# A change to a kernel

A Trainium2 kernel in Tile. Each change is traced through the code before it is run; then its result is given, and at the end why.

## The inputs

From the reference program:

~~~python
D_MODEL = 2048
BATCH = 1
SEQ = 256
DEPTH = 1
MEM_LEN = 256
EPS = 1e-6
GLA_HEADS = 4
GLA_DK = 128
GLA_DV = 256
GLA_WIDTH = GLA_HEADS * GLA_DV
GLA_KWIDTH = GLA_HEADS * GLA_DK
GLA_CHUNK = 64
GK_RANK = 16
GK_NORMALIZER = 16.0
FOX_HEADS = 8
FOX_DH = 64
FOX_WIDTH = FOX_HEADS * FOX_DH
FOX_BLOCK = 128
FORGET_BIAS_INIT = 3.0
MEM_HEADS = 4
MEM_DH = 128
MEM_WIDTH = MEM_HEADS * MEM_DH
N_BRANCH = 3
MIX_WIDTH = GLA_WIDTH + FOX_WIDTH + MEM_WIDTH
IN_SIZES = (
    GLA_KWIDTH, GLA_KWIDTH, GLA_WIDTH, GLA_WIDTH, GK_RANK,
    FOX_WIDTH, FOX_WIDTH, FOX_WIDTH, FOX_HEADS, FOX_WIDTH,
    MEM_WIDTH, MEM_WIDTH,
    N_BRANCH * D_MODEL,
)
IN_COLS = int(sum(IN_SIZES))
IN_OFFSETS = tuple(int(v) for v in np.cumsum(IN_SIZES)[:-1])
BRANCH_ROWS = (0, GLA_WIDTH, GLA_WIDTH + FOX_WIDTH, MIX_WIDTH)
kernel_name = "hybrid_gla_fox_mem_gated_merge"
_drawn_inputs = setup_inputs
def setup_inputs(seed: int = 0) -> dict:
    key = jax.random.key(seed)
    ks = jax.random.split(key, 16)
    f32 = jnp.float32
    x = jax.random.normal(ks[0], (BATCH, SEQ, D_MODEL), f32)
    mem = jax.random.normal(ks[1], (BATCH, MEM_LEN, D_MODEL), f32)
    norm_gain = 1.0 + 0.02 * jax.random.normal(ks[2], (DEPTH, D_MODEL), f32)
    w_in = jax.random.normal(ks[3], (DEPTH, D_MODEL, IN_COLS), f32) * D_MODEL ** -0.5
    w_gk_up = jax.random.normal(ks[4], (DEPTH, GK_RANK, GLA_KWIDTH), f32) * GK_RANK ** -0.5
    b_gk = 0.1 * jax.random.normal(ks[5], (DEPTH, GLA_KWIDTH), f32)
    gla_norm_gain = 1.0 + 0.02 * jax.random.normal(ks[6], (DEPTH, GLA_DV), f32)
    b_f = FORGET_BIAS_INIT + 0.1 * jax.random.normal(ks[7], (DEPTH, FOX_HEADS), f32)
    mem_norm_gain = 1.0 + 0.02 * jax.random.normal(ks[8], (DEPTH, D_MODEL), f32)
    w_mem_kv = jax.random.normal(ks[9], (DEPTH, D_MODEL, 2 * MEM_WIDTH), f32) * D_MODEL ** -0.5
    kb = jax.random.split(ks[10], 3)
    w_branch = jnp.concatenate([
        jax.random.normal(kb[0], (DEPTH, GLA_WIDTH, D_MODEL), f32) * GLA_WIDTH ** -0.5,
        jax.random.normal(kb[1], (DEPTH, FOX_WIDTH, D_MODEL), f32) * FOX_WIDTH ** -0.5,
        jax.random.normal(kb[2], (DEPTH, MEM_WIDTH, D_MODEL), f32) * MEM_WIDTH ** -0.5,
    ], axis=1)
    w_out = jax.random.normal(ks[11], (DEPTH, D_MODEL, D_MODEL), f32) * D_MODEL ** -0.5
    final_gain = 1.0 + 0.02 * jax.random.normal(ks[12], (D_MODEL,), f32)
    return {"x": x, "mem": mem, "norm_gain": norm_gain, "w_in": w_in, "w_gk_up": w_gk_up,
            "b_gk": b_gk, "gla_norm_gain": gla_norm_gain, "b_f": b_f,
            "mem_norm_gain": mem_norm_gain, "w_mem_kv": w_mem_kv, "w_branch": w_branch,
            "w_out": w_out, "final_gain": final_gain}
def setup_inputs(seed=0):
    import zlib
    import numpy as np
    out = dict(_drawn_inputs(seed))
    spreads = {}
    factors = {'norm_gain': 4.143,
     'b_gk': 4.278,
     'gla_norm_gain': 32.192,
     'b_f': 64.0,
     'mem_norm_gain': 8.0,
     'final_gain': 8.414}
    for name, (base, spread) in spreads.items():
        noise = np.random.default_rng([zlib.crc32(name.encode()), seed]).standard_normal(out[name].shape)
        drawn = base * np.exp(spread * noise) if base else spread * noise
        out[name] = __import__('jax').numpy.asarray(drawn.astype(out[name].dtype))
    for name, factor in factors.items():
        out[name] = (out[name] * factor).astype(out[name].dtype)
    return out
~~~

## The kernel

This version passes the check below. Parts that the changes do not touch are left out, as marked.

~~~python
import math
from contextlib import ExitStack
import numpy as np
import concourse.bass as bass
import concourse.tile as tile
from concourse import mybir
from concourse._compat import with_exitstack
F32 = mybir.dt.float32
F32R = mybir.dt.float32r
AF = mybir.ActivationFunctionType
ALU = mybir.AluOpType
AX = mybir.AxisListType
P = 128
S = 256
NT = S // P
D = 2048
KT = D // P
NB = 512
EPS = 1e-6
OFF = {}
_o = 0
for _n, _w in (
    ("gq", 512), ("gk", 512), ("gv", 1024), ("ggate", 1024), ("gdown", 16),
    ("fq", 512), ("fk", 512), ("fv", 512), ("flogit", 8), ("fgate", 512),
    ("mq", 512), ("mgate", 512), ("merge", 3 * D),
):
    OFF[_n] = _o
    _o += _w
IN_COLS = int(_o)
ORDER = [("in", OFF["gq"]), ("in", OFF["gk"]), ("in", OFF["gv"]), ("in", OFF["gv"] + NB),
         ("in", OFF["fq"]), ("in", OFF["fk"]), ("in", OFF["fv"]),
         ("kv", 0), ("kv", NB), ("in", OFF["mq"]),
         ("in", OFF["ggate"]), ("in", OFF["ggate"] + NB), ("in", OFF["fgate"]), ("in", OFF["mgate"])]
for _n in range(4):
    ORDER += [("in", OFF["merge"] + _b * D + _n * NB) for _b in range(3)]
    ORDER.append(("br", _n * NB))
ORDER += [("out", _n * NB) for _n in range(4)]
C_GAIN, C_MGAIN, C_BGK, C_GLAG, C_BF, C_N = 0, 16, 32, 36, 38, 39
QS = 128 ** -0.5
N_WARM = 7
STEPS = (32, 8, 2)
Q_OFF = (0, 96, 160)
Q_N = 192
BR_KT = (range(0, 8), range(8, 12), range(12, 16))
@with_exitstack
def body(ctx, tc, xw, memT, xn, memn, wall, wsm, wup, cst, fgain, out):
    nc = tc.nc
    MM = nc.tensor.matmul
    cpool = ctx.enter_context(tc.tile_pool(name="cpool", bufs=1))
    wpool = ctx.enter_context(tc.tile_pool(name="wpool", bufs=4))
    hpool = ctx.enter_context(tc.tile_pool(name="hpool", bufs=1))
    apool = ctx.enter_context(tc.tile_pool(name="apool", bufs=14))
    bpool = ctx.enter_context(tc.tile_pool(name="bpool", bufs=8))
    spool = ctx.enter_context(tc.tile_pool(name="spool", bufs=2))
    ps_acc = ctx.enter_context(tc.tile_pool(name="ps_acc", bufs=4, space=bass.MemoryType.PSUM))
    ps_att = ctx.enter_context(tc.tile_pool(name="ps_att", bufs=4, space=bass.MemoryType.PSUM))
    ctx.enter_context(tc.manual_schedule())
    uid = [0]
    def nm(s):
        uid[0] += 1
        return f"{s}{uid[0]}"
    def a4(shape, dt=F32):
        return apool.tile(shape, dt, tag="a4", name=nm("a"))
    def a2(shape, dt=F32):
        return bpool.tile(shape, dt, tag="a2", name=nm("b"))
    def acc():
        return ps_acc.tile([P, NB], F32, tag="acc", name=nm("acc"))
    def att():
        return ps_att.tile([P, NB], F32, tag="att", name=nm("att"))
    class Lane(list):
        skip = 0
        def pull(self):
            if self.skip > 0:
                self.skip -= 1
                return
            while self:
                try:
                    self.skip = (next(self[0]) or 1) - 1
                    return
                except StopIteration:
                    self.pop(0)
        def drain(self):
            while self:
                for _ in self[0]:
                    pass
                self.pop(0)
            self.skip = 0
    post, side, main = Lane(), Lane(), Lane()
    def gap(n):
        yield n
    def pull():
        post.pull()
        side.pull()
        main.pull()
    def split_w(src, hi, lo, cast=nc.scalar.copy):
        cast(hi, src)
        nc.vector.tensor_tensor(out=lo, in0=src, in1=hi.bitcast(F32), op=ALU.subtract)
    N_STREAM = len(ORDER) - 1
    raws, parts, last_w = {}, {}, {}
    done = [0, 0, 0]
    def whole(q):
        if q not in last_w:
            last_w[q] = tuple(hpool.tile([P, 4, NB], F32R, tag=f"{t}12_{q}", name=nm("last")) for t in "xm")
        return last_w[q]
    def w_load(upto):
        while done[0] <= min(upto, 4 * N_STREAM + 1):
            i, q = divmod(done[0], 4)
            if i == N_STREAM:
                q += 2
            if i:
                raws[done[0]] = wpool.tile([P, 4, NB], F32, tag="raw", name=nm("raw"), bufs=3)
                nc.sync.dma_start(raws[done[0]], wall[i - 1, :, 4 * q:4 * q + 4, :])
            done[0] += 1
    def w_cast(upto):
        while done[1] <= min(upto, 8 * N_STREAM + 3):
# ... lines 116 to 121 left out
            else:
                hi = wpool.tile([P, 2, NB], F32R, tag="hi", name=nm("hi"))
            if q < 4:
                lo = wpool.tile([P, 2, NB], F32R, tag="lo", name=nm("lo"))
                first_piece(q, s, hi, lo)
                done[2] += 1
                parts[n] = [hi, lo]
                if n == 7:
                    w_load(6)
            else:
                nc.scalar.copy(hi, raws[q][:, 2 * s:2 * s + 2, :])
                parts[n] = [hi]
    def w_sub(upto):
        while done[2] <= min(upto, 8 * N_STREAM + 3):
# ... lines 136 to 138 left out
            if n >= 8 * N_STREAM:
                lo = whole(q - 4 * N_STREAM + 2)[1][:, 2 * s:2 * s + 2, :]
            else:
                lo = wpool.tile([P, 2, NB], F32R, tag="lo", name=nm("lo"))
            nc.vector.tensor_tensor(out=lo, in0=raws[q][:, 2 * s:2 * s + 2, :], in1=parts[n][0].bitcast(F32),
                                    op=ALU.subtract)
            parts[n].append(lo)
            if s == 1:
                w_load(q + 3)
    nblk = [0]
    def w_block():
        i = nblk[0]
        nblk[0] += 1
        return i
    def w_kts(i, group=1):
        for p in range(8):
            n = 8 * i + p
            if p % group == 0:
                w_cast(n + 3)
            if group == 1:
                w_sub(n + 2)
            hi, lo = parts.pop(n)
            for k in range(2):
                yield 2 * p + k, hi[:, k, :], lo[:, k, :]
    def h_of(h, kt):
        return h[kt // 4][:, kt % 4]
    def natural(h, kts, wsrc):
        ps = [acc() for _ in range(NT)]
        first, last = kts[0], kts[-1]
        for kt, hi, lo in wsrc:
            hk = h_of(h, kt)
            for t in range(NT):
                h1 = hk[:, 0, t * P:(t + 1) * P]
                h2 = hk[:, 1, t * P:(t + 1) * P]
                MM(ps[t], lhsT=h1, rhs=hi, start=(kt == first), stop=False)
                MM(ps[t], lhsT=h1, rhs=lo, start=False, stop=False)
                MM(ps[t], lhsT=h2, rhs=hi, start=False, stop=(kt == last))
            pull()
        return ps
    def transposed(h, i, r, bank=acc, group=4):
        ps = [None] * 4
        held = []
        def copy(c):
            nc.scalar.copy(r[:, c, :], ps[c][:, S:])
        def add(c):
            nc.vector.tensor_tensor(out=r[:, c, :], in0=ps[c][:, :S], in1=r[:, c, :], op=ALU.add)
        for kt, hi, lo in w_kts(i, group // 2 or 1):
# ... lines 186 to 188 left out
            def high(c):
                if ps[c] is None:
                    ps[c] = bank()
                for kt, hi, lo in held:
                    MM(ps[c], lhsT=hi[:, c * P:(c + 1) * P], rhs=h_of(h, kt).rearrange("p a s -> p (a s)"),
                       start=(kt == 0), stop=False, skip_group_check=True)
            def low(c):
                for kt, hi, lo in held:
                    MM(ps[c][:, :S], lhsT=lo[:, c * P:(c + 1) * P], rhs=h_of(h, kt)[:, 0, :], start=False,
                       stop=(kt == KT - 1), skip_group_check=True)
# ... lines 199 to 220 left out
        def last():
            yield 1
            for c in rest:
                if c + 1 < 4:
                    copy(c + 1)
                add(c)
                yield 1
        post.append(last())
    def rsqrt(r, m4, n):
        p = spool.tile([P, n], F32, tag="nw_p", name=nm("nwp"))
        u = spool.tile([P, n], F32, tag="nw_u", name=nm("nwu"))
        nc.scalar.activation(p, m4, AF.Ln)
        nc.scalar.activation(p, p, AF.Exp, scale=-0.5)
        yield 3
        nc.vector.tensor_tensor(out=u, in0=p, in1=p, op=ALU.mult)
        nc.vector.scalar_tensor_tensor(out=u, in0=u, scalar=-1.0, in1=m4, op0=ALU.mult, op1=ALU.mult)
        nc.vector.scalar_tensor_tensor(out=r, in0=u, scalar=3.0, in1=p, op0=ALU.add, op1=ALU.mult)
    def rms_of(src, col, stage):
        ssq = spool.tile([P, NT, 2], F32, tag="ssq", name=nm("ssq"))
        held = []
        for wait in (5, 2):
            t = len(held) // 2
            for c in range(2):
                held.append(stage())
                nc.sync.dma_start(held[-1], src[:, t, c * 1024:(c + 1) * 1024])
            yield wait
        for i, raw in enumerate(held):
            nc.scalar.activation(raw, raw, AF.Square, accum_out=ssq[:, i // 2, i % 2:i % 2 + 1])
            yield (1, 4, 1, 1)[i]
        ms = spool.tile([P, NT], F32, tag="ms", name=nm("ms"))
        nc.vector.tensor_tensor(out=ms, in0=ssq[:, :, 0], in1=ssq[:, :, 1], op=ALU.add)
        nc.vector.tensor_scalar(ms, ms, 4.0 / D, 4 * EPS, ALU.mult, ALU.add)
        yield from rsqrt(col, ms, NT)
    def row_of(col, row, wait=2):
        dg = a2([P, NT, P])
        for t in range(NT):
            nc.vector.tensor_scalar(dg[:, t, :], ident, col[:, t:t + 1], None, ALU.mult)
        yield wait
        ps = att()
        MM(ps[:, :S], lhsT=ones, rhs=dg.rearrange("p t s -> p (t s)"), start=True, stop=True)
        yield 1
        nc.scalar.copy(row, ps[:, :S])
        yield 1
    cs = cpool.tile([P, C_N], F32, name="cs")
    nc.scalar.dma_start(cs, cst)
    warm = cpool.tile([P, 1], F32, name="warm")
    nc.gpsimd.memset(warm, 1.0)
    x12 = []
    nc.scalar.preload_act_table_set("natural_log_exp_and_others")
    ident = cpool.tile([P, P], F32, name="ident")
    ones = cpool.tile([P, P], F32, name="ones")
    nc.vector.memset(ones, 1.0)
    nc.gpsimd.affine_select(out=ident, in_=ones, pattern=[[-1, P]],
                            compare_op=ALU.is_equal, fill=0.0, base=0,
                            channel_multiplier=1)
    warm_ps = att()
    for _ in range(N_WARM):
        MM(warm_ps[:, :P], lhsT=ones, rhs=ones, start=True, stop=True)
    def high_x(h, raw, k, gc):
        nc.scalar.activation(h[:, k, 0, :], raw, AF.Copy, scale=gc)
    def low_x(h, raw, k, gc):
        nc.vector.scalar_tensor_tensor(out=h[:, k, 1, :], in0=raw, scalar=gc,
                                       in1=h[:, k, 0, :].bitcast(F32), op0=ALU.mult, op1=ALU.subtract)
    def new_h(tag, g):
        return hpool.tile([P, 4, 2, S], F32R, tag=f"{tag}{g}", name=nm(tag))
    m12 = []
    def split_mem(g, raw):
        for k in range(5):
            if k < 4:
                high_x(m12[g], raw[:, k, :], k, cs[:, C_MGAIN + 4 * g + k:C_MGAIN + 4 * g + k + 1])
            if k:
                low_x(m12[g], raw[:, k - 1, :], k - 1, cs[:, C_MGAIN + 4 * g + k - 1:C_MGAIN + 4 * g + k])
            yield 2
    def load_mem():
        for g in range(4):
            m12.append(new_h("m12_", g))
            raw = a4([P, 4, S])
            nc.sync.dma_start(raw, memT[:, 4 * g:4 * g + 4, :])
            yield 3
            if g:
                yield from split_mem(g - 1, old)
            old = raw
        yield 1
        yield from split_mem(3, old)
    def first_piece(g, s, hi, lo):
# ... lines 306 to 308 left out
        both = hpool.tile([P, 8 * S], F32, tag=f"m12_{p % 4}", name=nm("xw"))
        both = both[:, :6 * S].rearrange("p (k c) -> p k c", k=2)
        step = 1 if g < 2 else 2
        for k in range(0, 2, step):
            ks, kts = slice(k, k + step), slice(2 * p + k, 2 * p + k + step)
            cut = (0, S, 2 * S, 3 * S) if kts.start == 0 else (0, 3 * S)
            for a, b in zip(cut, cut[1:]):
                nc.sync.dma_start(both[:, ks, a:b], xw[:, kts, a:b])
            for j in range(k, k + step):
                kt = 2 * p + j
                high_x(x12[g], both[:, j, :S], kt % 4, cs[:, C_GAIN + kt:C_GAIN + kt + 1])
                low_x(x12[g], both[:, j, :S], kt % 4, cs[:, C_GAIN + kt:C_GAIN + kt + 1])
                for a in ((0, S) if kt == 0 else (0,)):
                    sl = slice(a, S if kt == 0 and a == 0 else NB)
                    split_w(both[:, j, S + sl.start:S + sl.stop], hi[:, j, sl], lo[:, j, sl])
        if (g, s) == (2, 1):
            nc.sync.dma_start(wsr, wsm)
            nc.sync.dma_start(w3r, wup)
    zs = []
    wsr = cpool.tile([P, KT, 24], F32, name="wsr")
    w3r = a2([96, 512])
    w3 = cpool.tile([96, 512], F32R, name="w3")
    sm = cpool.tile([64, S], F32, name="sm")
    def small():
        for g in range(2):
            z0 = a4([P, 8, P], F32)
            nc.gpsimd.memset(z0, 0.0)
            ws = a4([P, 8, P], F32R)
            nc.gpsimd.tensor_copy(ws, z0)
            zs.append(ws)
        yield 15
        for g in range(2):
            ws, wr = zs[g], wsr[:, 8 * g:8 * g + 8, :]
            for (a, b, wdt) in ((0, 0, 16), (32, 16, 8)):
                nc.vector.tensor_copy(ws[:, :, a:a + wdt], wr[:, :, b:b + wdt])
                nc.vector.tensor_tensor(out=ws[:, :, 64 + a:64 + a + wdt], in0=wr[:, :, b:b + wdt],
                                        in1=ws[:, :, a:a + wdt].bitcast(F32), op=ALU.subtract)
                yield 1
        nc.scalar.copy(w3, w3r)
        nc.vector.tensor_tensor(out=w3[32:64], in0=w3r[32:64], in1=w3[32:64].bitcast(F32), op=ALU.subtract)
        yield 2
        sp = att()
        for kt in range(KT):
            MM(sp, lhsT=zs[kt // 8][:, kt % 8, :], rhs=h_of(x12, kt).rearrange("p a s -> p (a s)"),
               start=(kt == 0), stop=(kt == KT - 1))
            if kt % 4 == 3:
                yield 1
        nc.scalar.copy(sm, sp[0:64, S:])
        nc.vector.tensor_tensor(out=sm, in0=sp[0:64, :S], in1=sm, op=ALU.add)
        nc.vector.tensor_tensor(out=sm, in0=sp[64:128, :S], in1=sm, op=ALU.add)
        yield 1
    xcol = cpool.tile([P, NT], F32, name="xcol")
    xrow = cpool.tile([P, S], F32, name="xrow")
    mcol = cpool.tile([P, NT], F32, name="mcol")
    mrow = cpool.tile([P, S], F32, name="mrow")
    G = {}
    def scale_T(r, row, by=1.0):
        nc.vector.scalar_tensor_tensor(out=r, in0=r, scalar=by, in1=row.unsqueeze(1).to_broadcast([P, 4, S]),
                                       op0=ALU.mult, op1=ALU.mult)
    def proj_T(h, *then):
        r = a4([P, 4, S])
        transposed(h, w_block(), r)
        for t in then:
            post.append(t(r))
        return r
    def scaled(row, by=1.0):
        def then(r):
            yield 1
            scale_T(r, row(), by)
        return then
    def proj_N(h, col):
        ps = natural(h, range(KT), w_kts(w_block()))
        r = a4([P, NT, NB])
        def evac():
            for t in range(NT):
                nc.scalar.activation(r[:, t, :], ps[t], AF.Copy, scale=col[:, t:t + 1])
                yield 1
        post.append(evac())
        return r
    gmask = cpool.tile([P, len(STEPS), Q_N], F32, name="gmask")
    gpair = cpool.tile([P, 64], F32, name="gpair")
    dpool = ctx.enter_context(tc.tile_pool(name="dpool", bufs=1, space=bass.MemoryType.DRAM))
    drow = dpool.tile([1, 8 * S], F32, name="drow")
    def make_masks():
        nc.gpsimd.memset(gmask, 1.0)
        for li, s in enumerate(STEPS):
            for b in range(3):
                w, nb = (3 - b) * s, 32 // s
                mk_ = gmask[:, li, Q_OFF[b]:Q_OFF[b] + nb * w].rearrange("p (b s) -> p b s", s=w)
                nc.gpsimd.affine_select(out=mk_, in_=mk_, pattern=[[-4 * s, nb], [0, w]],
                                        compare_op=ALU.is_ge, fill=0.0, base=-b * s, channel_multiplier=1)
                nc.gpsimd.affine_select(out=mk_, in_=mk_, pattern=[[4 * s, nb], [0, w]],
                                        compare_op=ALU.is_ge, fill=0.0, base=(b + 1) * s - 1, channel_multiplier=-1)
        nc.gpsimd.affine_select(out=gpair, in_=ones[:, :64], pattern=[[-2, 64]], compare_op=ALU.is_equal,
                                fill=0.0, base=0, channel_multiplier=1)
    def scale_first():
        yield from rms_of(xn, xcol, lambda: a4([P, 1024]))
        yield from row_of(xcol, xrow)
        nc.vector.tensor_tensor(out=sm, in0=sm, in1=xrow[0:64], op=ALU.mult)
        scale_T(G["q"], xrow, QS)
        yield 1
        G["row"] = xrow
    def log_sigmoid(*args):
        for dst, u, tmp in args:
            nc.scalar.activation(tmp, u, AF.Abs)
        for dst, u, tmp in args:
            nc.scalar.activation(tmp, tmp, AF.Exp, scale=-1.0)
        yield 3
        nc.scalar.preload_act_table_set("natural_log")
        for dst, u, tmp in args:
            nc.scalar.activation(tmp, tmp, AF.Ln, bias=1.0)
        nc.scalar.preload_act_table_set("natural_log_exp_and_others")
        yield 3
        for dst, u, tmp in args:
            nc.vector.scalar_tensor_tensor(out=dst, in0=u, scalar=0.0, in1=tmp,
                                           op0=ALU.min, op1=ALU.subtract)
        yield 1
    def gla_decay():
# ... lines 427 to 429 left out
        fc = G["fc"] = cpool.tile([64, 2, S], F32, name="fc")
        z3 = a2([96, S], F32R)
        nc.scalar.copy(z3[0:32], sm[0:32])
        nc.scalar.copy(z3[32:64], sm[0:32])
        nc.vector.tensor_tensor(out=z3[64:96], in0=sm[0:32], in1=z3[0:32].bitcast(F32), op=ALU.subtract)
        yield 2
        for c in range(2):
            ps = att()
            for j in range(2):
                h = 2 * c + j
                MM(ps[:, j * S:(j + 1) * S], lhsT=w3[:, h * P:(h + 1) * P], rhs=z3,
                   start=True, stop=True)
            yield 1
            for j in range(2):
                h = 2 * c + j
                nc.vector.tensor_scalar(gu[:, h, :], ps[:, j * S:(j + 1) * S],
                                        cs[:, C_BGK + h:C_BGK + h + 1], None, ALU.add)
        nc.vector.tensor_scalar(fl, fl, cs[32:40, C_BF:C_BF + 1], None, ALU.add)
        yield 1
        one = a4([P, 4, S])
        nc.gpsimd.memset(one, 1.0)
        nc.gpsimd.memset(one.rearrange("p h (t i) -> p h t i", t=2)[:, :, :, 0:1], 0.0)
        yield from log_sigmoid((gu, gu, gt), (fc[32:40, 1, :], fl, fc[32:40, 0, :]))
        gB = a4([P, 1024])
        for c in range(2):
            nc.vector.tensor_tensor_scan(out=gB[:, c * 512:(c + 1) * 512],
                                         data0=one[:, 2 * c:2 * c + 2].rearrange("p h s -> p (h s)"),
                                         data1=gu[:, 2 * c:2 * c + 2].rearrange("p h s -> p (h s)"),
                                         initial=0.0, op0=ALU.mult, op1=ALU.add)
            yield 1
        G["B"] = gB
    def fox_decay():
        fc = G["fc"]
        nc.vector.tensor_tensor_scan(out=fc[32:40, 0, :], data0=ones[32:40, 0:1].to_broadcast([8, S]),
                                     data1=fc[32:40, 1, :], initial=0.0, op0=ALU.mult, op1=ALU.add)
        nc.vector.tensor_scalar(fc[32:40, 1, :], fc[32:40, 0, :], -1.0, None, ALU.mult)
        nc.sync.dma_start(drow.rearrange("o (h s) -> (o h) s", h=8), fc[32:40, 1, :])
        yield 2
    def fox_masks():
        first = a4([P, 8, P])
        second = [a4([P, 4, S]) for _ in range(2)]
        rows = drow.rearrange("o (h s) -> o h s", h=8)
        nc.sync.dma_start(first, rows[:, :, :P].to_broadcast([P, 8, P]))
        for g in range(2):
            nc.sync.dma_start(second[g], rows[:, 4 * g:4 * g + 4, :].to_broadcast([P, 4, S]))
        for tri in (first, second[0][:, :, P:], second[1][:, :, P:]):
            nc.gpsimd.affine_select(out=tri, in_=tri, pattern=[[0, tri.shape[1]], [-1, P]], compare_op=ALU.is_ge,
                                    fill=-1e30, base=0, channel_multiplier=1)
        G["fmask"] = lambda h, t: second[h // 4][:, h % 4, :] if t else first[:, h, :]
        yield 1
    def gla_scores():
        gB, gq, gk = G["B"], G["q"], G["k"]
        gqf, gkf = gq.rearrange("p h s -> p (h s)"), gk.rearrange("p h s -> p (h s)")
        B4 = gB.rearrange("p (h t i) -> p h t i", h=4, t=2)
        def blocks(x, half, s):
            return x[:, 512 * half:512 * half + 512].rearrange("p (b s) -> p b s", s=s)
        def of_q(Q, b, s):
            w = (3 - b) * s
            return Q[:, :, Q_OFF[b]:Q_OFF[b] + 32 * (3 - b)].rearrange("p e (b s) -> p e b s", s=w)
        def later(x, half, b, s):
            v = blocks(x, half, 4 * s)[:, :, (b + 1) * s:]
            return v.rearrange("p (e b) s -> p e b s", e=4)
        def prep_keys(s):
            E = a4([P, 1024])
            Bv = gB.rearrange("p (b s) -> p b s", s=s)
            nc.vector.tensor_tensor(out=E.rearrange("p (b s) -> p b s", s=s),
                                    in0=Bv[:, :, s - 1:s].to_broadcast([P, 1024 // s, s]), in1=Bv,
                                    op=ALU.subtract)
            return E
        def prep_queries(s, half):
            Q = a4([P, 4, Q_N])
            for b in range(3):
                w, nb = (3 - b) * s, 32 // s
                end = blocks(gB, half, 4 * s)[:, :, (b + 1) * s - 1:(b + 1) * s]
                nc.vector.tensor_tensor(
                    out=of_q(Q, b, s), in0=later(gB, half, b, s),
                    in1=end.rearrange("p (e b) s -> p e b s", e=4).to_broadcast([P, 4, nb, w]),
                    op=ALU.subtract)
            return Q
        def times_q(Q, s, half):
            for b in range(3):
                nc.vector.tensor_tensor(out=of_q(Q, b, s), in0=of_q(Q, b, s),
                                        in1=later(gqf, half, b, s), op=ALU.mult)
        def pick(v, u):
            return v[:, :, u].rearrange("p (e b) -> p e b", e=4)
        def prep_pairs(half):
            Q = a4([P, 4, Q_N])
            Bh = blocks(gB, half, 2)
            nc.vector.tensor_tensor(out=Q[:, :, :64], in0=pick(Bh, 1), in1=pick(Bh, 0), op=ALU.subtract)
            nc.scalar.copy(Q[:, :, 64:], gqf[:, 512 * half:512 * half + 512].rearrange(
                "p (e i) -> p e i", e=4))
            return Q
        def times_odd(Q, half):
            nc.vector.tensor_tensor(out=Q[:, :, :64], in0=Q[:, :, :64],
                                    in1=pick(blocks(gqf, half, 2), 1), op=ALU.mult)
        gA = G["A"] = a4([P, 8, P])
        nc.gpsimd.memset(gA, 0.0)
        U32 = mybir.dt.uint32
        cd = a4([P, 4, 2, P])
        nc.vector.tensor_tensor(out=cd[:, :, 0, :], in0=B4[:, :, 0, P - 1:P].to_broadcast([P, 4, P]),
                                in1=B4[:, :, 0, :], op=ALU.subtract)
        yield 2
        nc.scalar.activation(cd[:, :, 0, :], cd[:, :, 0, :], AF.Exp, scale=1.0 / 16)
        nc.scalar.activation(cd[:, :, 1, :], B4[:, :, 1, :], AF.Exp, scale=1.0 / 16)
        yield 3
        nc.vector.tensor_tensor(out=cd[:, :, 0, :], in0=cd[:, :, 0, :], in1=gk[:, :, :P], op=ALU.mult)
        nc.vector.tensor_tensor(out=cd[:, :, 1, :], in0=cd[:, :, 1, :], in1=gq[:, :, P:], op=ALU.mult)
        yield 2
        ps = att()
        for h in range(4):
            MM(ps[:, h * P:(h + 1) * P], lhsT=cd[:, h, 0, :], rhs=cd[:, h, 1, :], start=True, stop=True)
        yield 1
        gX = G["X"] = a2([P, 4, P])
        nc.scalar.copy(gX, ps.rearrange("p (a b) -> p a b", a=4))
        yield from fox_decay()
        for li in range(len(STEPS) + 1):
            s = STEPS[li] if li < len(STEPS) else None
            Qs = []
            if s:
                E = prep_keys(s)
                yield 2
                nc.scalar.activation(E, E, AF.Exp, scale=1.0 / 16)
                Qs.append(prep_queries(s, 0))
                yield 2
                nc.vector.tensor_tensor(out=E, in0=E, in1=gkf, op=ALU.mult)
                nc.scalar.activation(Qs[0], Qs[0], AF.Exp, scale=1.0 / 16)
                yield 2
                Qs.append(prep_queries(s, 1))
                yield 2
                nc.scalar.activation(Qs[1], Qs[1], AF.Exp, scale=1.0 / 16)
                times_q(Qs[0], s, 0)
                yield 2
                times_q(Qs[1], s, 1)
                yield 2
            else:
                E = gkf
                for half in range(2):
                    Qs.append(prep_pairs(half))
                yield 2
                for half in range(2):
                    odd = Qs[half][:, :, :64]
                    nc.scalar.activation(odd, odd, AF.Exp, scale=1.0 / 16)
                yield 2
                for half in range(2):
                    times_odd(Qs[half], half)
                yield 2
            for c in range(4):
                ps = att()[:, :2 * Q_N].rearrange("p (a b) -> p a b", a=2)
                for j in range(2):
                    e = 2 * c + j
                    MM(ps[:, j, :], lhsT=E[:, e * P:(e + 1) * P], rhs=Qs[c // 2][:, e % 4, :],
                       start=True, stop=True)
                A2 = gA[:, 2 * c:2 * c + 2, :]
                if s:
                    places = [(A2.rearrange("p a (b s) -> p a b s", s=4 * s)[:, :, :, (b + 1) * s:],
                               gmask[:, li, Q_OFF[b]:Q_OFF[b] + 32 * (3 - b)].rearrange(
                                   "p (b s) -> p b s", s=(3 - b) * s),
                               ps[:, :, Q_OFF[b]:Q_OFF[b] + 32 * (3 - b)].rearrange(
                                   "p a (b s) -> p a b s", s=(3 - b) * s)) for b in range(3)]
                else:
                    places = [(A2.rearrange("p a (b s) -> p a b s", s=2)[:, :, :, 1], gpair, ps[:, :, :64]),
                              (A2, ident, ps[:, :, 64:])]
                yield 1
                for dst, mask, src in places:
                    nc.vector.copy_predicated(
                        dst, mask.bitcast(U32).unsqueeze(1).to_broadcast(list(src.shape)), src)
            yield 1
    def gla_out():
        oa = G["o"] = [a4([P, 1024]) for _ in range(NT)]
        gss = cpool.tile([P, NT, 4], F32, name="gss")
        for t in range(NT):
            for c in range(2):
                ps = att()
                for j in range(2):
                    h = 2 * c + j
                    o = ps[:, j * 256:(j + 1) * 256]
                    vs = slice(j * 256, (j + 1) * 256)
                    if t == 1:
                        MM(o, lhsT=G["X"][:, h, :], rhs=gv[c][:, 0, vs], start=True, stop=False)
                    MM(o, lhsT=G["A"][:, 2 * h + t, :], rhs=gv[c][:, t, vs], start=(t == 0), stop=True)
                yield 1
                nc.vector.tensor_copy(oa[t][:, c * NB:(c + 1) * NB], ps)
                for j in range(2):
                    h = 2 * c + j
                    junk = a2([P, 256])
                    nc.scalar.activation(junk, ps[:, j * 256:(j + 1) * 256], AF.Square,
                                         accum_out=gss[:, t, h:h + 1])
                yield 1
        nc.vector.tensor_scalar(gss, gss, 4.0 / 256, 4 * EPS, ALU.mult, ALU.add)
        yield 4
        grs = cpool.tile([P, NT, 4], F32, name="grs")
        yield from rsqrt(grs.rearrange("p t h -> p (t h)"), gss.rearrange("p t h -> p (t h)"), 8)
        G["rstd"] = grs
        yield 1
    def fox():
        ob = G["ob"] = a4([P, 4, S])
        sums = cpool.tile([P, 8, NT], F32, name="fsum")
        mx = cpool.tile([P, 8, NT], F32, name="fmx")
        tiles = ((0, slice(0, P)), (1, slice(P, 3 * P)))
        sbs, pts = {}, {}
        pss, sbs, tps, pts = {}, {}, {}, {}
        def scores(p):
            for e in range(2):
                pss[2 * p + e] = att()
            for t, sl in tiles:
                for e in range(2):
                    q_, k_ = (x[64 * e:64 * e + 64, p, :] for x in (fq, fk))
                    MM(pss[2 * p + e][:, sl], lhsT=q_[:, t * P:(t + 1) * P], rhs=k_[:, :(t + 1) * P],
                       start=True, stop=True)
        def masked(h):
            sb = sbs[h] = a2([P, 3 * P])
            for t, sl in tiles:
                nc.vector.tensor_tensor_reduce(
                    out=sb[:, sl], in0=pss[h][:, sl], in1=G["fmask"](h, t), scale=1.0, scalar=-3e38,
                    op0=ALU.add, op1=ALU.max, accum_out=mx[:, h, t:t + 1])
            nc.vector.tensor_scalar(mx[:, h, :], mx[:, h, :], -1.0, None, ALU.mult)
        def exps(h):
            for t, sl in tiles:
                nc.scalar.activation(sbs[h][:, sl], sbs[h][:, sl], AF.Exp, bias=mx[:, h, t:t + 1],
                                     accum_out=sums[:, h, t:t + 1])
        def normed(h):
            nc.vector.reciprocal(sums[:, h, :], sums[:, h, :])
            for t, sl in tiles:
                nc.vector.tensor_scalar(sbs[h][:, sl], sbs[h][:, sl], sums[:, h, t:t + 1], None, ALU.mult)
        def trans(h):
            tps[h] = att()
            for c in range(3):
                nc.tensor.transpose(tps[h][:, c * P:(c + 1) * P], sbs[h][:, c * P:(c + 1) * P], ident)
        def moved(h):
            pts[h] = a2([P, 3 * P])
            nc.vector.tensor_copy(pts[h], tps[h][:, :3 * P])
        def values(p):
            po = att()
            for a, b, j, sl in ((0, S, 0, slice(0, S)), (P, S, 1, slice(S, 3 * P))):
                for e in range(2):
                    h = 2 * p + e
                    MM(po[64 * e:64 * e + 64, a:b], lhsT=fv[:, j, h * 64:(h + 1) * 64], rhs=pts[h][:, sl],
                       start=(j == 0), stop=(j == 1), skip_group_check=True)
            return po
        for k in range(6):
            this, last = (2 * k, 2 * k + 1), (2 * k - 2, 2 * k - 1)
            if k >= 2:
                po = values(k - 2)
                yield 1
                nc.scalar.copy(ob[:, k - 2, :], po[:, :S])
            if 1 <= k < 5:
                for h in last:
# ... lines 677 to 693 left out
    def memory():
        om = G["om"] = a4([P, 4, S])
        mx = cpool.tile([P, 4, NT], F32, name="mmx")
        sums = cpool.tile([P, 4, NT], F32, name="msum")
        prs, pts = {}, {}
        yield 5
        for h in range(6):
            if h >= 2:
                if h % 2 == 0:
                    po = att().rearrange("p (h s) -> p h s", h=2)
                for m in range(2):
                    MM(po[:, h % 2, :], lhsT=mv[:, m, (h - 2) * P:(h - 1) * P], rhs=pts[h - 2][:, m, :],
                       start=(m == 0), stop=(m == 1))
                yield 1
                if h % 2 == 1:
                    nc.scalar.copy(om[:, h - 3:h - 1, :], po)
            if 1 <= h < 5:
                pt_ps = att().rearrange("p (m s) -> p m s", m=2)
                for m in range(2):
                    for t in range(NT):
                        nc.tensor.transpose(pt_ps[:, m, t * P:(t + 1) * P],
                                            prs[h - 1][:, t, m * P:(m + 1) * P], ident)
                yield 1
                pt = pts[h - 1] = a2([P, 2, S])
                nc.vector.tensor_copy(pt, pt_ps)
            if h < 4:
                ps = att().rearrange("p (t s) -> p t s", t=NT)
                pr = prs[h] = a2([P, NT, S])
                for t in range(NT):
                    MM(ps[:, t, :], lhsT=mqT[:, h, t * P:(t + 1) * P], rhs=mkT[:, h, :], start=True, stop=True)
                yield 1
                nc.vector.tensor_reduce(mx[:, h, :], ps, AX.X, ALU.max)
                nc.vector.tensor_scalar(mx[:, h, :], mx[:, h, :], -QS, None, ALU.mult)
                yield 1
                for t in range(NT):
                    nc.scalar.activation(pr[:, t, :], ps[:, t, :], AF.Exp, bias=mx[:, h, t:t + 1], scale=QS,
                                         accum_out=sums[:, h, t:t + 1])
                yield 2
# ... lines 732 to 736 left out
    def to_T(first, src, gain):
        for c in range(4):
            ct = first + c
            g, k = ct // 4, ct % 4
            if oT[g] is None:
                oT[g] = hpool.tile([P, 4, 2, S], F32R, tag=f"m12_{g}", name=nm("oT"))
# ... lines 743 to 748 left out
            nc.vector.scalar_tensor_tensor(out=oT[g][:, k, 1, :], in0=ps[:, :S], scalar=sc,
                                           in1=oT[g][:, k, 0, :].bitcast(F32), op0=ALU.mult, op1=ALU.subtract)
    def silu_gate(dst, rstd):
        ps = natural(x12, range(KT), w_kts(w_block()))
        def evac():
            zs = [a2([P, NB]) for _ in range(NT)]
            for t in range(NT):
                nc.scalar.activation(zs[t], ps[t], AF.Copy, scale=xcol[:, t:t + 1])
            yield 2
            for t in range(NT):
                for j in range(2):
                    sl = slice(j * 256, (j + 1) * 256)
                    nc.vector.scalar_tensor_tensor(out=dst(t)[:, sl], in0=dst(t)[:, sl],
                                                   scalar=rstd()[:, t, j:j + 1], in1=zs[t][:, sl],
                                                   op0=ALU.mult, op1=ALU.mult)
                yield 1
            for t in range(NT):
                nc.scalar.activation(zs[t], zs[t], AF.Sigmoid)
            yield 2
            for t in range(NT):
                nc.vector.tensor_tensor(out=dst(t), in0=dst(t), in1=zs[t], op=ALU.mult)
                yield 1
        return evac()
    def silu_gate_T(key, g):
        def then(z):
# ... lines 774 to 782 left out
            oT[g] = hpool.tile([P, 4, 2, S], F32R, tag=f"m12_{g}", name=nm("oT"))
# ... lines 784 to 838 left out
    def open_gate(ps, gt_):
        for t in range(NT):
            yield 1
            nc.scalar.activation(gt_[:, t, :], ps[t], AF.Sigmoid, scale=xcol[:, t:t + 1])
    def gated(br, ps, gt_, y):
        for t in range(NT):
            yield 1
            nc.vector.tensor_tensor(out=gt_[:, t, :], in0=ps[t], in1=gt_[:, t, :], op=ALU.mult)
        if br:
            for t in range(NT):
                yield 1
                nc.vector.tensor_tensor(out=y[:, t, :], in0=y[:, t, :], in1=gt_[:, t, :], op=ALU.add)
# ... lines 851 to 856 left out
        src = w_kts(w_block())
# ... lines 858 to 864 left out
    fs = [cpool.tile([P, 6], F32, name=f"fs{t}") for t in range(NT)]
    SQ = float((4.0 / D) ** 0.5)
    def residual(n, t, ps, sl, i):
        xt = xr[n][:, t, sl]
        nc.vector.tensor_tensor(out=xt, in0=ps, in1=xt, op=ALU.add)
        sq = a2([P, NB])
        nc.scalar.activation(sq[:, sl], xt, AF.Square, scale=SQ, accum_out=fs[t][:, i:i + 1])
        g = fg[n // 2][:, (n % 2) * NB + sl.start:(n % 2) * NB + sl.stop]
        nc.vector.tensor_tensor(out=xt, in0=xt, in1=g, op=ALU.mult)
    def residual_in_psum(n, t, ps, sl, i):
        sq = a2([P, NB])
        nc.scalar.activation(sq[:, sl], ps, AF.Square, scale=SQ, accum_out=fs[t][:, i:i + 1])
    def finish(t, n_sums, last=None):
        f = spool.tile([P, 6], F32, tag="fin", name=nm("fin"))
# ... lines 879 to 899 left out
    def y_of(kt):
        return yT[kt // 4][(kt % 4) // 2][:, kt % 2]
    def out_mm(ps, kt, t, hi, lo):
        yy = y_of(kt)
        h1 = yy[:, 0, t * P:(t + 1) * P]
        h2 = yy[:, 1, t * P:(t + 1) * P]
        MM(ps, lhsT=h1, rhs=hi, start=(kt == 0), stop=False)
        MM(ps, lhsT=h1, rhs=lo, start=False, stop=False)
        MM(ps, lhsT=h2, rhs=hi, start=False, stop=(kt == KT - 1))
    fg = [a4([P, 1024]) for _ in range(2)]
    def late_loads():
        held = []
        def last_quarter(q):
            held.append(hpool.tile([P, 4, NB], F32, tag="mx"[q] + "12_3", name=nm("lraw")))
            nc.sync.dma_start(held[q], wall[len(ORDER) - 2, :, 4 * q:4 * q + 4, :])
        def tokens(n):
            xr.append(a4([P, NT, NB]))
            nc.sync.dma_start(xr[n], xn[:, :, n * NB:(n + 1) * NB])
        def gains(c):
            nc.sync.dma_start(fg[c], fgain[:, c * 1024:(c + 1) * 1024].to_broadcast([P, 1024]))
# ... lines 920 to 967 left out
        src = w_kts(wb)
        ps = [acc() for _ in range(NT)]
        for kt, hi, lo in src:
# ... lines 971 to 975 left out
        def evac(n=n, ps=ps):
            for t in range(NT):
                yield 1
                residual(n, t, ps[t], slice(0, NB), n)
# ... lines 980 to 982 left out
    def kp(w):
        return w.reshape(KT, P, -1).transpose(1, 0, 2)
# ... lines 985 to 987 left out
    blocks = [mats[m][:, o:o + NB] for m, o in ORDER]
# ... lines 989 to 1006 left out
def kernel(**inputs):
    import concourse.bacc as bacc
    from concourse.bass_utils import run_bass_kernel_spmd
    arrays = {k: np.ascontiguousarray(v) for k, v in _layout(inputs).items()}
    nc = bacc.Bacc("TRN2", target_bir_lowering=False, num_devices=1)
    args = [nc.dram_tensor(k, v.shape, mybir.dt.from_np(v.dtype), kind="ExternalInput").ap()
            for k, v in arrays.items()]
    args.append(nc.dram_tensor("out", (S, D), F32, kind="ExternalOutput").ap())
    with tile.TileContext(nc) as tc:
        body(tc, *args)
    r = run_bass_kernel_spmd(nc, [arrays], core_ids=[0])
    return r.results[0]["out"].reshape(1, S, D)
~~~

## The check

Each version is built for the chip and then run in the instruction-level simulator with its race detector on. The run must end, and the outputs must be finite and agree with the reference within bounds. A version can fail by a data race, a semaphore race, a deadlock, NaN or inf, wrong values, a read of memory that it has not written, or a refusal by the build. The simulator fills memory that was never written with NaN and refuses most reads of bytes that still belong to an earlier tile. Tile gives a tile its slot at its first write; tiles of one tag take their slots in the order in which the code first writes them, while other ready work may be reordered; a deadlock over slots is found when the kernel is built.

## Change 1, to the kernel above

~~~diff
--- before.py
+++ after.py
@@ -39,7 +39,6 @@
 QS = 128 ** -0.5
 N_WARM = 7
 STEPS = (32, 8, 2)
-Q_OFF = (0, 96, 160)
 Q_N = 192
 BR_KT = (range(0, 8), range(8, 12), range(12, 16))
 @with_exitstack
@@ -385,22 +384,24 @@
                 yield 1
         post.append(evac())
         return r
-    gmask = cpool.tile([P, len(STEPS), Q_N], F32, name="gmask")
-    gpair = cpool.tile([P, 64], F32, name="gpair")
+    gmask = [cpool.tile([P, 3, 4 * n], F32, name=f"gmask{n}") for n in (1, 4)]
+    gpair = cpool.tile([P, 1, 64], F32, name="gpair")
+    gdiag = cpool.tile([P, 1, P], F32, name="gdiag")
     dpool = ctx.enter_context(tc.tile_pool(name="dpool", bufs=1, space=bass.MemoryType.DRAM))
     drow = dpool.tile([1, 8 * S], F32, name="drow")
     def make_masks():
-        nc.gpsimd.memset(gmask, 1.0)
-        for li, s in enumerate(STEPS):
-            for b in range(3):
-                w, nb = (3 - b) * s, 32 // s
-                mk_ = gmask[:, li, Q_OFF[b]:Q_OFF[b] + nb * w].rearrange("p (b s) -> p b s", s=w)
-                nc.gpsimd.affine_select(out=mk_, in_=mk_, pattern=[[-4 * s, nb], [0, w]],
-                                        compare_op=ALU.is_ge, fill=0.0, base=-b * s, channel_multiplier=1)
-                nc.gpsimd.affine_select(out=mk_, in_=mk_, pattern=[[4 * s, nb], [0, w]],
-                                        compare_op=ALU.is_ge, fill=0.0, base=(b + 1) * s - 1, channel_multiplier=-1)
-        nc.gpsimd.affine_select(out=gpair, in_=ones[:, :64], pattern=[[-2, 64]], compare_op=ALU.is_equal,
-                                fill=0.0, base=0, channel_multiplier=1)
+        for mk_, s in zip(gmask, STEPS[1:]):
+            nc.gpsimd.memset(mk_, 1.0)
+            for sign, base in ((1, 0), (-1, s - 1)):
+                nc.gpsimd.affine_select(out=mk_, in_=mk_, pattern=[[-sign * s, 3], [-4 * sign * s, 32 // s]],
+                                        compare_op=ALU.is_ge, fill=0.0, base=base, channel_multiplier=sign)
+        nc.gpsimd.affine_select(out=gpair[:, 0, :], in_=ones[:, :64], pattern=[[-2, 64]],
+                                compare_op=ALU.is_equal, fill=0.0, base=0, channel_multiplier=1)
+        nc.gpsimd.tensor_copy(gdiag[:, 0, :], ident)
+        for mk_ in (*gmask, gpair, gdiag):
+            n = mk_.shape[2]
+            for w in (n // 2, n // 4):
+                nc.gpsimd.tensor_tensor(out=mk_[:, :, :w], in0=mk_[:, :, :w], in1=mk_[:, :, w:2 * w], op=ALU.add)
     def scale_first():
         yield from rms_of(xn, xcol, lambda: a4([P, 1024]))
         yield from row_of(xcol, xrow)
@@ -484,11 +485,13 @@
         def blocks(x, half, s):
             return x[:, 512 * half:512 * half + 512].rearrange("p (b s) -> p b s", s=s)
         def of_q(Q, b, s):
-            w = (3 - b) * s
-            return Q[:, :, Q_OFF[b]:Q_OFF[b] + 32 * (3 - b)].rearrange("p e (b s) -> p e b s", s=w)
+            w, n = (3 - b) * s, Q_N if s == 32 else Q_N // 4
+            v = Q.rearrange("p e (j c) -> p (e j) c", c=n)
+            lo = sum((3 - i) * n // 6 for i in range(b))
+            return v[:, :, lo:lo + (3 - b) * n // 6].rearrange("p e (b s) -> p e b s", s=w)
         def later(x, half, b, s):
             v = blocks(x, half, 4 * s)[:, :, (b + 1) * s:]
-            return v.rearrange("p (e b) s -> p e b s", e=4)
+            return v.rearrange("p (e b) s -> p e b s", b=max(8 // s, 1))
         def prep_keys(s):
             E = a4([P, 1024])
             Bv = gB.rearrange("p (b s) -> p b s", s=s)
@@ -499,31 +502,33 @@
         def prep_queries(s, half):
             Q = a4([P, 4, Q_N])
             for b in range(3):
-                w, nb = (3 - b) * s, 32 // s
                 end = blocks(gB, half, 4 * s)[:, :, (b + 1) * s - 1:(b + 1) * s]
+                dst = of_q(Q, b, s)
                 nc.vector.tensor_tensor(
-                    out=of_q(Q, b, s), in0=later(gB, half, b, s),
-                    in1=end.rearrange("p (e b) s -> p e b s", e=4).to_broadcast([P, 4, nb, w]),
+                    out=dst, in0=later(gB, half, b, s),
+                    in1=end.rearrange("p (e b) s -> p e b s", b=dst.shape[2]).to_broadcast(list(dst.shape)),
                     op=ALU.subtract)
             return Q
         def times_q(Q, s, half):
             for b in range(3):
                 nc.vector.tensor_tensor(out=of_q(Q, b, s), in0=of_q(Q, b, s),
                                         in1=later(gqf, half, b, s), op=ALU.mult)
+        def odd(x):
+            return x.rearrange("p e (j c) -> p (e j) c", j=4)[:, :, :16]
         def pick(v, u):
-            return v[:, :, u].rearrange("p (e b) -> p e b", e=4)
+            return v[:, :, u].rearrange("p (e b) -> p e b", b=16)
         def prep_pairs(half):
             Q = a4([P, 4, Q_N])
             Bh = blocks(gB, half, 2)
-            nc.vector.tensor_tensor(out=Q[:, :, :64], in0=pick(Bh, 1), in1=pick(Bh, 0), op=ALU.subtract)
-            nc.scalar.copy(Q[:, :, 64:], gqf[:, 512 * half:512 * half + 512].rearrange(
-                "p (e i) -> p e i", e=4))
+            nc.vector.tensor_tensor(out=odd(Q), in0=pick(Bh, 1), in1=pick(Bh, 0), op=ALU.subtract)
+            nc.scalar.copy(Q.rearrange("p e (j c) -> p (e j) c", j=4)[:, :, 16:], blocks(gqf, half, 32))
             return Q
         def times_odd(Q, half):
-            nc.vector.tensor_tensor(out=Q[:, :, :64], in0=Q[:, :, :64],
-                                    in1=pick(blocks(gqf, half, 2), 1), op=ALU.mult)
+            nc.vector.tensor_tensor(out=odd(Q), in0=odd(Q), in1=pick(blocks(gqf, half, 2), 1), op=ALU.mult)
         gA = G["A"] = a4([P, 8, P])
         nc.gpsimd.memset(gA, 0.0)
+        gD = a2([P, 8, 32])
+        nc.gpsimd.memset(gD, 0.0)
         U32 = mybir.dt.uint32
         cd = a4([P, 4, 2, P])
         nc.vector.tensor_tensor(out=cd[:, :, 0, :], in0=B4[:, :, 0, P - 1:P].to_broadcast([P, 4, P]),
@@ -567,33 +572,49 @@
                     Qs.append(prep_pairs(half))
                 yield 2
                 for half in range(2):
-                    odd = Qs[half][:, :, :64]
-                    nc.scalar.activation(odd, odd, AF.Exp, scale=1.0 / 16)
+                    nc.scalar.activation(odd(Qs[half]), odd(Qs[half]), AF.Exp, scale=1.0 / 16)
                 yield 2
                 for half in range(2):
                     times_odd(Qs[half], half)
                 yield 2
-            for c in range(4):
-                ps = att()[:, :2 * Q_N].rearrange("p (a b) -> p a b", a=2)
-                for j in range(2):
-                    e = 2 * c + j
-                    MM(ps[:, j, :], lhsT=E[:, e * P:(e + 1) * P], rhs=Qs[c // 2][:, e % 4, :],
-                       start=True, stop=True)
-                A2 = gA[:, 2 * c:2 * c + 2, :]
-                if s:
-                    places = [(A2.rearrange("p a (b s) -> p a b s", s=4 * s)[:, :, :, (b + 1) * s:],
-                               gmask[:, li, Q_OFF[b]:Q_OFF[b] + 32 * (3 - b)].rearrange(
-                                   "p (b s) -> p b s", s=(3 - b) * s),
-                               ps[:, :, Q_OFF[b]:Q_OFF[b] + 32 * (3 - b)].rearrange(
-                                   "p a (b s) -> p a b s", s=(3 - b) * s)) for b in range(3)]
-                else:
-                    places = [(A2.rearrange("p a (b s) -> p a b s", s=2)[:, :, :, 1], gpair, ps[:, :, :64]),
-                              (A2, ident, ps[:, :, 64:])]
-                yield 1
-                for dst, mask, src in places:
-                    nc.vector.copy_predicated(
-                        dst, mask.bitcast(U32).unsqueeze(1).to_broadcast(list(src.shape)), src)
-            yield 1
+            if li == 0:
+                pss = [att().rearrange("p (e i) -> p e i", e=4) for _ in range(2)]
+                off, n_q = (0, 96, 160), 3
+            else:
+                ps = att()[:, :8 * 48].rearrange("p (e i) -> p e i", e=8)
+                off, n_q = (0, 48, 96, 144), 4
+            for e in range(8):
+                for j in range(n_q):
+                    n = 96 - 32 * j if li == 0 else 48
+                    dst = pss[e // 4][:, e % 4, P - n:] if li == 0 else ps[:, e, :]
+                    MM(dst[32 * j:32 * j + 32], lhsT=E[:, e * P + 32 * j:e * P + 32 * j + 32],
+                       rhs=Qs[e // 4][:, e % 4, off[j]:off[j] + n], start=True, stop=True,
+                       skip_group_check=True)
+            if li == 0:
+                places = []
+            elif s:
+                m = gmask[li - 1][:, :, :8 // s or 1]
+                places = [(gD.rearrange("p e (b s) -> p e b s", s=4 * s)[:, :, :, (b + 1) * s:],
+                           m[:, b:b + 1, :].unsqueeze(3),
+                           ps[:, :, (0, 24, 40)[b]:(24, 40, 48)[b]].rearrange("p e (b s) -> p e b s", s=(3 - b) * s))
+                          for b in range(3)]
+            else:
+                places = [(gD.rearrange("p e (b s) -> p e b s", s=2)[:, :, :, 1], gpair[:, :, :16], ps[:, :, :16]),
+                          (gD, gdiag[:, :, :32], ps[:, :, 16:])]
+            yield 1
+            if li == 0:
+                for j in range(3):
+                    q = slice(32 * j, 32 * j + 32)
+                    for c in range(2):
+                        (nc.scalar.copy if j == 1 else nc.vector.tensor_copy)(
+                            gA[q, 4 * c:4 * c + 4, q.stop:], pss[c][q, :, q.stop:])
+            for dst, mask, src in places:
+                nc.vector.copy_predicated(dst, mask.bitcast(U32).to_broadcast(list(src.shape)), src)
+            yield 3
+        for j in range(4):
+            q = slice(32 * j, 32 * j + 32)
+            (nc.scalar.copy if j % 2 else nc.vector.tensor_copy)(gA[q, :, q], gD[q])
+        yield 9
     def gla_out():
         oa = G["o"] = [a4([P, 1024]) for _ in range(NT)]
         gss = cpool.tile([P, NT, 4], F32, name="gss")
~~~

### Trace

1. Hunks in order.
- `Q_OFF` is removed.
- Masks in `cpool`: `gmask` becomes [P,3,4] and [P,3,16]; `gpair` [P,1,64]; new `gdiag` [P,1,128]; all built and folded on GpSimd.
- `of_q` and `later`: new block layout of Q (tag a4, [P,4,192]).
- `prep_queries`: broadcast shape taken from `dst`.
- `odd`, `pick`, `prep_pairs`, `times_odd`: pair layout of 48 columns; new `gD` [P,8,32], tag a2.
- Score matmuls become M=32 column tiles in `att` banks; copies into `gA`, predicated copies into `gD`, a final `gD` to `gA` copy; yields 3 and 9.

2. Removed names. Every printed use of `Q_OFF` is deleted. The local `odd = ...` goes too, so the function `odd` is not shadowed. The call of `make_masks` is left out.

3. Mask pairing: `zip(gmask, STEPS[1:])` gives the 4-wide mask s=8 and the 16-wide mask s=2; the pattern count `32 // s` is 4 and 16, matching. Sign 1 keeps p − s·b − 4s·B ≥ 0; sign −1 keeps s−1 − p + s·b + 4s·B ≥ 0. So the mask is 1 where key p lies in sub-block b of block B.

4. Fold, `for w in (n // 2, n // 4)`. For n=4: columns 0:2 += 2:4, then column 0 += 1, so column 0 holds the sum over all B: (p mod 32)//8 == b. For n=16: column c<4 sums B = c, c+4, c+8, c+12, that is block c within p's quadrant. `gpair`: column c<16 is 1 where p mod 32 = 2c. `gdiag`: column c<32 is 1 where p mod 32 = c. Output columns :w and in1 columns w:2w are disjoint. Each Pool instruction reads the partitions its own core wrote. The reads `m = gmask[li - 1][:, :, :8 // s or 1]` take widths 1 and 4, `gpair[:, :, :16]`, `gdiag[:, :, :32]`: exactly the folded parts.

5. `of_q`, s=32: n=192, view [P,4,192], lo = 0, 96, 160, widths 96, 64, 32, shape [P,4,1,w]. `later` has 4 blocks of 128, b=max(0,1)=1: [P,4,1,w]. Equal.
s=8: n=48, view [P,16,48], lo = 0, 24, 40, widths 24, 16, 8, w = 24, 16, 8: [P,16,1,w]; `later` has 16 blocks of 32, b=1. Equal.
s=2: widths 24, 16, 8 with w = 6, 4, 2: [P,16,4,w]; `later` has 64 blocks of 8, b=4: [P,16,4,w]. Equal. `end` splits the same way. All 192 columns of each e are written before `Exp` reads the whole Q.

6. Pairs: `pick` gives 256 values as [P,16,16], matching `odd(Q)`; `blocks(gqf, half, 32)` is [P,16,32], matching columns 16:48. Q is fully written.

7. Level 0 matmuls. j=0: n=96, rhs 0:96, output partitions 0:32, columns 32:128 of slot e%4. j=1: n=64, rhs 96:160, partitions 32:64, columns 64:128. j=2: n=32, rhs 160:192, partitions 64:96, columns 96:128. Keys of quadrant j meet the queries after it, decayed to the end of block j on both sides (`prep_keys(32)` and `end`). The copies read `pss[c][q, :, q.stop:]`, with q.stop = 32, 64, 96: the written columns only. `gA[q, 4c:4c+4, q.stop:]` matches e = 4c + e%4.

8. Do the repeated `start=True` matmuls harm each other? The Trainium skill, "PSUM — Partial Sum Buffer", states that a first matmul clears the written-bits over its bank and quadrants but leaves the data. Every group here is a single matmul with start and stop, so nothing accumulates and earlier columns survive. All operands start at partition 0 with K=128, one row tile; the same page permits column tiles to share a bank on disjoint partitions.

9. Levels 1 to 3: `ps` is [P,8,48], 384 fp32 of 512. e=0, j=0: partitions 0:32, columns 0:48, rhs 0:48. e=7, j=3: partitions 96:128, columns 336:384, lhsT columns 992:1024, rhs 144:192 of `Qs[1][:, 3]`. All 128 partitions by 384 columns are written before the predicated reads.

10. Is the output at partition 96 legal? Level 0 stops at j=2; level 1 with `n_q` 4 is the first matmul output starting at partition 96 with 32 columns. The passing code shows starts at 0 and 64 only (`po[64 * e:64 * e + 64, a:b]`). The Trainium skill, "TensorE: Matmul & The Clock Gate", lists tile positions 0/32/64/96, takes the column tile from the output's start partition, and reports a measured 4×4 packing. It also records, for the bus that feeds the last column group, a hardware bug marked not supported, and its column-only measurement uses three tiles. No tile position is passed in the call. Whether the builder accepts base partition 96 the printed lines do not decide; the suspicion stays open as a build refusal.

11. Predicated copies. s=8: dst `gD` as [P,8,1,32][..., (b+1)·8:] is [P,8,1,24/16/8]; src slices 0:24, 24:40, 40:48 give the same; mask [P,1,1,1] broadcasts. s=2: dst [P,8,4,6/4/2], src equal, mask [P,1,4,1]. Pairs: dst [P,8,16] odd columns, key 2c against query 2c+1; diagonal [P,8,32] from columns 16:48. The three levels and the diagonal write disjoint (key, query) pairs and cover all keys up to the query within 32. Masks are 1.0 or 0.0 as before. One input is in PSUM, and the SBUF operands start at partition 0. For s=8 the mask has step 0 in every free dim, which is new.

12. `gD` is zeroed by `memset(gD, 0.0)` before any predicated write. The last loop copies `gD[q]` [32,8,32] into `gA[q, :, q]`, same partitions, disjoint from the level 0 columns `q.stop:`. Columns below stay at the memset zero. `gA` equals the old matrix.

13. Bank sharing: the scalar copy (j=1) and vector copies read the same `pss[c]` bank, in different quadrants, and Tile orders two engines on one bank of a tile. No collision follows.

14. Slots. Level 0 holds two `att` tiles of 4, released by copies one yield later. `gD` holds one a2 slot of 8 from the start of `gla_scores` to its end, beside `w3r`/`z3` (already read) and `gX`. The passing levels took 8 pulls in this part each; now 4 each plus 9 at the end, 25 against 32, so the lane finishes earlier. The lines that place `gla_scores`, `gla_out`, `fox` and `memory` in lanes are left out, so a2 overlap and the readiness of `gv` cannot be counted. The `yield 9` is a retiming of this lane. SBUF: `gmask` shrinks from 2304 bytes to 240, `gdiag` adds 512; net smaller.

15. Weighing. Indices, masks and coverage all close, so wrong values or unwritten reads are not found. Open points, by order met: the matmul output at partition 96 (step 10, build), then a slot cycle or early `gv` use from the extra a2 tile and shorter lane (step 14); neither is shown by printed lines. The riskiest new access is `dst[96:128]`, closed by the listed tile positions, and its read `ps[:, :, 16:]` is closed by `n_q` = 4 covering all partitions. The forecast is a pass, with a build refusal as the main alternative.

Verdict before the run: it passes the check (chance of passing: 62 in 100).

### Result

The version passed the check.

## Why change 1 passed

A near version read memory that it had not written, or went out of bounds:

~~~text
RuntimeError: Attempt to read data for psum tensor att166_1111 (id: 23) accessed memory that's potentially conflicting with
  - att19_175 (line 68, id: 3)
  - att85_632 (line 68, id: 11)
~~~

From that version to this one:

~~~diff
--- before.py
+++ after.py
@@ -385,5 +385,4 @@
         post.append(evac())
         return r
-    gblock = cpool.tile([P, P], F32, name="gblock")
     gmask = [cpool.tile([P, 3, 4 * n], F32, name=f"gmask{n}") for n in (1, 4)]
     gpair = cpool.tile([P, 1, 64], F32, name="gpair")
@@ -392,7 +391,4 @@
     drow = dpool.tile([1, 8 * S], F32, name="drow")
     def make_masks():
-        nc.gpsimd.affine_select(out=gblock.rearrange("p (b s) -> p b s", s=32),
-                                in_=ones.rearrange("p (b s) -> p b s", s=32), pattern=[[32, 4], [0, 32]],
-                                compare_op=ALU.is_ge, fill=0.0, base=-1, channel_multiplier=-1)
         for mk_, s in zip(gmask, STEPS[1:]):
             nc.gpsimd.memset(mk_, 1.0)
@@ -596,5 +592,5 @@
                        skip_group_check=True)
             if li == 0:
-                places = [(gA[:, 4 * c:4 * c + 4, :], gblock.unsqueeze(1), pss[c]) for c in range(2)]
+                places = []
             elif s:
                 m = gmask[li - 1][:, :, :8 // s or 1]
@@ -607,4 +603,10 @@
                           (gD, gdiag[:, :, :32], ps[:, :, 16:])]
             yield 1
+            if li == 0:
+                for j in range(3):
+                    q = slice(32 * j, 32 * j + 32)
+                    for c in range(2):
+                        (nc.scalar.copy if j == 1 else nc.vector.tensor_copy)(
+                            gA[q, 4 * c:4 * c + 4, q.stop:], pss[c][q, :, q.stop:])
             for dst, mask, src in places:
                 nc.vector.copy_predicated(dst, mask.bitcast(U32).to_broadcast(list(src.shape)), src)
~~~

The exposed place is level 0 of the scores, where the matmuls fill only part of each `att` bank. With `n = 96 - 32 * j` and `n_q` 3, `dst[32 * j:32 * j + 32]` of `pss[e // 4][:, e % 4, P - n:]` writes columns 32:128, 64:128 and 96:128 on partitions 0:32, 32:64 and 64:96. Nothing is written on partitions 96:128. The copies read `pss[c][q, :, q.stop:]` for `j in range(3)`, exactly those regions, and the rest of `gA` comes from its memset and from `gD`.

The near version passed all of `pss[c]` as the source of `copy_predicated`. That covers 128×128 elements per e, of which 32×192 were written. Its `gblock` mask (p < 32·b) selects only written blocks, but the access pattern spans the rest. The deciding rule is the check's: most reads of bytes that still belong to an earlier tile are refused. The message fits: `att166_1111`, likely one of `pss`, conflicts with `att19_175` and `att85_632`, likely earlier owners of that bank. On a chip the mask would likely discard the stale values; not run.

The kernel before the change also read PSUM through `copy_predicated`. There, 128-column `lhsT` matmuls wrote all partitions of `[:, :2 * Q_N]`. Levels 1 to 3 keep full coverage through `n_q` 4.

The trace in hindsight. Step 7 decided it: the copies read "the written columns only". Step 9 closed levels 1 to 3.

Step 14 is false in "took 8 pulls in this part each" and "25 against 32, so the lane finishes earlier". The old code had four `yield 1` in the `c` loop plus one, 5 per level and 20 in all. The new count is 4×4+9 = 25, so the lane ends 5 pulls later, and step 15's "shorter lane" falls with it. Step 14's lane placement rested on left-out lines.

The result settles that the build accepts a matmul output at partition 96 (step 10) and that `gD` causes no a2 slot cycle. Chip behaviour at partition 96: not run.

To carry over. When full-height matmuls are replaced by 32-partition column tiles of differing widths, list the partitions and columns written in each PSUM tile and check that every reader's access pattern lies inside them. A predicate mask does not shrink what the simulator counts as read.
